# A change to a kernel

A Trainium2 kernel in Tile. Each change is traced through the code before it is run; then its result is given, and at the end why.

## The inputs

From the reference program:

~~~python
D_MODEL = 1024
BATCH = 1
SEQ = 256
DEPTH = 1
CHUNK = 64
Q_BLOCK = 128
HG_HEADS = 8
HG_DK = 128
HG_DV = D_MODEL // HG_HEADS
HG_KW = HG_HEADS * HG_DK
HG_VW = HG_HEADS * HG_DV
FOX_HEADS = 8
FOX_DH = 128
FOX_W = FOX_HEADS * FOX_DH
MEM_LEN = 256
MEM_HEADS = 4
MEM_DH = D_MODEL // MEM_HEADS
D_FF = 2816
N_BRANCH = 2
EPS = 1e-6
IN_SPLITS = [HG_KW, HG_KW, HG_VW, HG_VW, FOX_W, FOX_W, FOX_W, FOX_HEADS, N_BRANCH * D_MODEL]
IN_COLS = sum(IN_SPLITS)
IN_OFFSETS = list(np.cumsum(IN_SPLITS)[:-1])
kernel_name = "hgrn2_fox_macaron_sandwich_hybrid"
_drawn_inputs = setup_inputs
def setup_inputs(seed: int = 0) -> dict:
    key = jax.random.key(seed)
    ks = iter(jax.random.split(key, 40))
    f32 = jnp.float32
    def w(shape, fan_in):
        return jax.random.normal(next(ks), shape, f32) * (fan_in ** -0.5)
    def gain(shape):
        return 1.0 + 0.05 * jax.random.normal(next(ks), shape, f32)
    L, D = DEPTH, D_MODEL
    return {
        "x": jax.random.normal(next(ks), (BATCH, SEQ, D), f32),
        "mem": jax.random.normal(next(ks), (BATCH, MEM_LEN, D), f32),
        "ffn1_pre_g": gain((L, D)),
        "ffn1_w_in": w((L, D, 2 * D_FF), D),
        "ffn1_w_down": w((L, D_FF, D), D_FF),
        "ffn1_post_g": gain((L, D)),
        "mix_pre_g": gain((L, D)),
        "w_in": w((L, D, IN_COLS), D),
        "hg_lb_logits": 0.5 * jax.random.normal(next(ks), (L + 1, HG_HEADS, HG_DK), f32),
        "hg_norm_g": gain((L, HG_VW)),
        "fox_f_bias": 1.0 + 0.5 * jax.random.normal(next(ks), (L, FOX_HEADS), f32),
        "w_branch_a": w((L, HG_VW, D), HG_VW),
        "w_branch_b": w((L, FOX_W, D), FOX_W),
        "b_gate": 0.02 * jax.random.normal(next(ks), (L, N_BRANCH * D), f32),
        "w_out": w((L, D, D), D),
        "mix_post_g": gain((L, D)),
        "mem_pre_g": gain((L, D)),
        "mem_kv_g": gain((L, D)),
        "w_mq": w((L, D, D), D),
        "w_mkv": w((L, D, 2 * D), D),
        "w_mo": w((L, D, D), D),
        "mem_post_g": gain((L, D)),
        "ffn2_pre_g": gain((L, D)),
        "ffn2_w_in": w((L, D, 2 * D_FF), D),
        "ffn2_w_down": w((L, D_FF, D), D_FF),
        "ffn2_post_g": gain((L, D)),
    }
def setup_inputs(seed=0):
    import zlib
    import numpy as np
    out = dict(_drawn_inputs(seed))
    spreads = {}
    factors = {'b_gate': 8.0, 'ffn2_pre_g': 2.951, 'ffn2_post_g': 4.199}
    for name, (base, spread) in spreads.items():
        noise = np.random.default_rng([zlib.crc32(name.encode()), seed]).standard_normal(out[name].shape)
        drawn = base * np.exp(spread * noise) if base else spread * noise
        out[name] = __import__('jax').numpy.asarray(drawn.astype(out[name].dtype))
    for name, factor in factors.items():
        out[name] = (out[name] * factor).astype(out[name].dtype)
    return out
~~~

## The kernel

This version passes the check below.

~~~python
import math
from contextlib import ExitStack, contextmanager
import concourse.bass as bass
import concourse.tile as tile
from concourse import mybir
from concourse.masks import make_identity
from concourse._compat import with_exitstack
F32 = mybir.dt.float32
F32R = mybir.dt.float32r
I32 = mybir.dt.int32
AF = mybir.ActivationFunctionType
ALU = mybir.AluOpType
AX = mybir.AxisListType
P = 128
D = 1024
T = 256
KB = D // P
D_FF = 2816
FC = 256
NFF = D_FF // FC
EPS = 1e-6
BIG = 1e30
LEVELS = (0, 1, 2, 4, 8, 16, 32)
STAG = 3
WARM = 5
LATE = 18
_ORDER = [
    ("f1_in", 4 * NFF), ("f1_dn", 2 * NFF),
    ("q_a", 8), ("f_a", 8), ("i_a", 8), ("g_a", 8), ("q_b", 8), ("k_b", 8), ("v_b", 8),
    ("f_b", 1), ("gates", 16), ("br_a", 8), ("br_b", 8), ("w_out", 8),
    ("mk", 8), ("mv", 8), ("mq", 8), ("mo", 8),
    ("f2_in", 4 * NFF), ("f2_dn", 2 * NFF),
]
_AT = {}
_n = 0
for _name, _cnt in _ORDER:
    _AT[_name] = _n
    _n += _cnt
N_UNITS = _n
@with_exitstack
def block_kernel(ctx: ExitStack, tc: tile.TileContext, wts, x_in, xT_in, mem_in, memT_in, cols, rows, fbias, masks, out, dbg=None):
    nc = tc.nc
    V, S, G, PE = nc.vector, nc.scalar, nc.gpsimd, nc.tensor
    cp = ctx.enter_context(tc.tile_pool(name="consts", bufs=1))
    wp = ctx.enter_context(tc.tile_pool(name="weights", bufs=4))
    mp = ctx.enter_context(tc.tile_pool(name="data", bufs=21))
    sp = ctx.enter_context(tc.tile_pool(name="small", bufs=8))
    dp = ctx.enter_context(tc.tile_pool(name="dram", bufs=1, space=bass.MemoryType.DRAM))
    pp = ctx.enter_context(tc.tile_pool(name="psum", bufs=2, space=bass.MemoryType.PSUM))
    log = []
    def MM(*args, **kw):
        log.append(PE.matmul(*args, **kw).ins)
    @contextmanager
    def after(i):
        with tc.high_priority(), tc.issue_after(log[i]):
            yield
    count = [0]
    def nm(s):
        count[0] += 1
        return f"{s}_{count[0]}"
    def m4(shape, dt=F32, n="m"):
        return mp.tile(shape, dt, tag="m4", name=nm(n))
    def s1(n=1, dt=F32, name="s"):
        return sp.tile([P, n], dt, tag=f"s{n}", name=nm(name), bufs=16)
    def acc():
        return pp.tile([P, 512], F32, tag="acc", name=nm("acc"), bufs=4)
    def mm():
        return pp.tile([P, 512], F32, tag="mm", name=nm("mm"), bufs=2)
    def trp():
        return pp.tile([P, 512], F32, tag="tr", name=nm("tr"), bufs=2)
    cache = {}
    def unit(name, i, parts=1):
        u = _AT[name] + i
        if u not in cache:
            raw = wp.tile([P, D], F32, tag="raw", name=nm("raw"), bufs=4)
            hi = wp.tile([P, D], F32R, tag="hi", name=nm("hi"), bufs=8)
            lo = wp.tile([P, D], F32R, tag="lo", name=nm("lo"), bufs=8)
            for a in range(0, D, D // parts):
                cut = slice(a, a + D // parts)
                nc.sync.dma_start(raw[:, cut], wts[u][:, cut])
                S.copy(hi[:, cut], raw[:, cut])
                V.tensor_tensor(out=lo[:, cut], in0=raw[:, cut], in1=hi[:, cut].bitcast(F32), op=ALU.subtract)
            cache[u] = (hi, lo)
        return cache[u]
    def chunk(name, c):
        return [unit(name, 4 * c + i) for i in range(4)]
    def blk(units, kb):
        hi, lo = units[kb // 2]
        o = (kb % 2) * 512
        return hi[:, o : o + 512], lo[:, o : o + 512]
    def split(hi, lo, src):
        S.copy(hi, src)
        V.tensor_tensor(out=lo, in0=src, in1=hi.bitcast(F32), op=ALU.subtract)
    class Pair:
        def __init__(self, n=2):
            self.h, self.l = [], []
            for _ in range(n):
                self.more()
        def more(self):
            self.h.append(m4([P, 4, T], F32R, "hT"))
            self.l.append(m4([P, 4, T], F32R, "lT"))
        def hi(self, kb, a=0, b=T):
            return self.h[kb // 4][:, kb % 4, a:b]
        def lo(self, kb, a=0, b=T):
            return self.l[kb // 4][:, kb % 4, a:b]
    def proj_tok(ps, X, units, h):
        a, b = h * P, h * P + P
        for kb in range(KB):
            wh, wl = blk(units, kb)
            MM(ps, X.hi(kb, a, b), wh, start=(kb == 0), stop=False)
            MM(ps, X.hi(kb, a, b), wl, start=False, stop=False)
            MM(ps, X.lo(kb, a, b), wh, start=False, stop=(kb == KB - 1))
    def proj_col(ps, X, units, cb):
        a, b = cb * P, cb * P + P
        for kb in range(KB):
            wh, wl = blk(units, kb)
            MM(ps, wh[:, a:b], X.hi(kb), start=(kb == 0), stop=False)
            MM(ps, wh[:, a:b], X.lo(kb), start=False, stop=False)
            MM(ps, wl[:, a:b], X.hi(kb), start=False, stop=(kb == KB - 1))
    def proj_col2(X, units, cbs):
        ps = mm()
        for j, cb in enumerate(cbs):
            proj_col(ps[:, j * T : (j + 1) * T], X, units, cb)
        return ps.rearrange("p (c t) -> p c t", c=2)
    def proj_first(X, units, banks):
        outs = [bank()[:, :T] for bank in banks]
        for kb in range(KB):
            wh, wl = blk(units, kb)
            for cb in range(4):
                a, b = cb * P, cb * P + P
                MM(outs[cb], wh[:, a:b], X.hi(kb), start=(kb == 0), stop=False)
                MM(outs[cb], wh[:, a:b], X.lo(kb), start=False, stop=False)
                MM(outs[cb], wl[:, a:b], X.hi(kb), start=False, stop=(kb == KB - 1))
        return outs[:2], outs[2:]
    def bc(a, shape, dim):
        return a.unsqueeze(dim).to_broadcast(shape)
    ones = cp.tile([P, P], F32, name="ones")
    V.memset(ones, 1.0)
    ident = cp.tile([P, P], F32, name="ident")
    make_identity(nc, ident)
    warm = s1(name="warm")
    S.activation(warm, ones[:, 0:1], AF.Exp)
    wps = trp()
    for _ in range(WARM):
        MM(wps[:, :P], ones, ones, start=True, stop=True)
    cols_s = cp.tile([P, 80], F32, name="cols_s")
    S.dma_start(cols_s, cols)
    xs = cp.tile([P, 2, D], F32, name="xs")
    fb_s = cp.tile([8, 1], F32, name="fb_s")
    G.dma_start(fb_s, fbias)
    masks_s = cp.tile([P, len(LEVELS), 64], I32, name="masks_s")
    G.dma_start(masks_s, masks)
    junk = cp.tile([P, 512], F32, name="junk")
    G_F1, G_MIX, G_MEM, G_KV, G_F2, G_HG, C_LB, C_BG = 0, 8, 16, 24, 32, 40, 48, 64
    def rstd_of(s, scaled=True):
        v = s1(name="v")
        V.tensor_scalar(out=v, in0=s[:, 0:1], scalar1=s[:, 1:2], scalar2=D * EPS, op0=ALU.add, op1=ALU.add)
        y = s1(name="y")
        V.tensor_scalar(out=y.bitcast(I32), in0=v.bitcast(I32), scalar1=-0.5, scalar2=1597463007.0, op0=ALU.mult, op1=ALU.add)
        for c in (3.0, 12.0, 768.0):
            t = s1(name="t")
            V.scalar_tensor_tensor(out=t, in0=v, scalar=y, in1=y, op0=ALU.mult, op1=ALU.mult)
            y2 = s1(name="y")
            V.scalar_tensor_tensor(out=y2, in0=t, scalar=c, in1=y, op0=ALU.subtract, op1=ALU.mult)
            y = y2
        if not scaled:
            return y
        r = s1(name="rstd")
        V.tensor_scalar(out=r, in0=y, scalar1=-1.0 / 256.0, scalar2=None, op0=ALU.mult)
        return r
    def ssq(dst, src):
        S.activation(junk[:, : src.shape[-1]], src, AF.Square, accum_out=dst)
    def rstd_x(src):
        s = s1(2, name="ss2")
        for j in range(2):
            ssq(s[:, j : j + 1], src[j])
        return rstd_of(s)
    def x_halves(h):
        return [xs[:, h, 0:512], xs[:, h, 512:]]
    def row_of(r2):
        ps = trp()
        for h in range(2):
            dg = sp.tile([P, P], F32, tag="diag", name=nm("diag"), bufs=2)
            V.tensor_scalar(out=dg, in0=ident, scalar1=r2[h], scalar2=None, op0=ALU.mult)
            MM(ps[:, h * P : (h + 1) * P], ones, dg, start=True, stop=True)
        row = sp.tile([P, T], F32, tag="row", name=nm("row"), bufs=2)
        S.copy(row, ps[:, :T])
        return row
    def gain_split(X, kb, src, g, a=0, b=T):
        gs = cols_s[:, g + kb : g + kb + 1]
        S.activation(X.hi(kb, a, b), src, AF.Copy, scale=gs)
        V.scalar_tensor_tensor(out=X.lo(kb, a, b), in0=src, scalar=gs, in1=X.hi(kb, a, b).bitcast(F32), op0=ALU.mult, op1=ALU.subtract)
    def to_T(X, src, h, g):
        for q in range(2):
            ps = trp()
            for j in range(4):
                kb = 4 * q + j
                PE.transpose(ps[:, j * P : (j + 1) * P], src(kb), ident)
            for j in range(4):
                gain_split(X, 4 * q + j, ps[:, j * P : (j + 1) * P], g, h * P, h * P + P)
    def x_blocks(h):
        return lambda kb: xs[:, h, kb * P : (kb + 1) * P]
    def score_psum():
        return [p[:, a * T : (a + 1) * T] for p in (acc(), acc()) for a in range(2)]
    def load_row(i):
        r = m4([P, D], n="grow")
        nc.sync.dma_start(r, rows[i : i + 1, :].partition_broadcast(P) if False else rows[i].partition_broadcast(P))
        return r
    def post(ps, h, grow, factor=1.0):
        s = s1(2, name="ss2")
        ts = []
        for j in range(2):
            ssq(s[:, j : j + 1], ps[j])
            t = sp.tile([P, 512], F32, tag="z2", name=nm("post"), bufs=4)
            V.scalar_tensor_tensor(out=t, in0=ps[j], scalar=-factor / 256.0, in1=grow[:, j * 512 : (j + 1) * 512], op0=ALU.mult, op1=ALU.mult)
            ts.append(t)
        r = rstd_of(s, scaled=False)
        for t, xh in zip(ts, x_halves(h)):
            V.scalar_tensor_tensor(out=xh, in0=t, scalar=r, in1=xh, op0=ALU.mult, op1=ALU.add)
    def ffn(w_in, w_dn, X, r2, row, n_tok, i_row, first_half, second_half=None):
        acts = {}
        def scale_row(z, ps):
            if isinstance(ps, list):
                for i in range(2):
                    V.tensor_tensor(out=z[:, i], in0=ps[i], in1=row, op=ALU.mult)
            else:
                V.tensor_tensor(out=z, in0=ps, in1=bc(row, [P, 2, T], 1), op=ALU.mult)
        def act_tok(c, h):
            ps = mm()
            proj_tok(ps, X, chunk(w_in, c), h)
            sg = sp.tile([P, FC], F32, tag="sg", name=nm("sg"), bufs=2)
            S.activation(sg, ps[:, :FC], AF.Silu, scale=r2[h])
            a = sp.tile([P, FC], F32, tag="at", name=nm("at"), bufs=2)
            V.scalar_tensor_tensor(out=a, in0=ps[:, FC:], scalar=r2[h], in1=sg, op0=ALU.mult, op1=ALU.mult)
            return a
        def act_T(a, h, act):
            tr = trp()
            for j in range(2):
                PE.transpose(tr[:, j * P : (j + 1) * P], a[:, j * P : (j + 1) * P], ident)
            split(act[:, 0, :, h * P : (h + 1) * P], act[:, 1, :, h * P : (h + 1) * P], tr[:, :FC].rearrange("p (j t) -> p j t", j=2))
        def act_col(c, act, first=None):
            u = chunk(w_in, c)
            if first:
                pg, pu = proj_first(X, u, first)
            else:
                pg = proj_col2(X, u, (0, 1))
            z = m4([P, 2, 2, T], n="z")
            scale_row(z[:, 0], pg)
            S.activation(z[:, 0], z[:, 0], AF.Silu)
            if not first:
                pu = proj_col2(X, u, (2, 3))
            scale_row(z[:, 1], pu)
            V.tensor_tensor(out=z[:, 0], in0=z[:, 0], in1=z[:, 1], op=ALU.mult)
            split(act[:, 0], act[:, 1], z[:, 0])
        def down(c, h, n):
            act = acts[c]
            ns = slice(n * 512, (n + 1) * 512)
            o = accs[h][n]
            for j in range(2):
                wh, wl = unit(w_dn, 2 * c + j)
                ah = act[:, 0, j, h * P : (h + 1) * P]
                al = act[:, 1, j, h * P : (h + 1) * P]
                for i, (a, w) in enumerate(((ah, wh), (ah, wl), (al, wh))):
                    MM(o, a, w[:, ns], start=(c == 0 and j == 0 and i == 0), stop=(c == NFF - 1 and j == 1 and i == 2))
        late = None
        for c in range(n_tok):
            acts[c] = m4([P, 2, 2, T], F32R, "act")
        for h in range(2):
            m = len(log)
            for c in range(n_tok):
                n = len(log)
                ev = act_tok(c, h)
                if late:
                    with after(n + 9):
                        late()
                late = (lambda ev=ev, c=c, h=h: act_T(ev, h, acts[c]))
            if h == 0 and n_tok:
                second_half(m)
        accs = None
        done = 0
        if callable(row):
            row = row()
        for c in range(n_tok, NFF):
            acts[c] = m4([P, 2, 2, T], F32R, "act")
            n = len(log)
            act_col(c, acts[c], {0: [acc] * 4, 1: [mm, mm, trp, trp]}.get(c))
            if late:
                with after(n + 22):
                    late()
                late = None
            if c == 6:
                grow = load_row(i_row)
            if accs is None:
                accs = [[acc(), acc()], [acc(), acc()]]
            while done < min(c, NFF - STAG):
                for h in range(2):
                    for n in range(2):
                        down(done, h, n)
                done += 1
        for c in range(NFF - STAG, NFF):
            for n in range(2):
                down(c, 0, n)
        post(accs[0], 0, grow, 0.5)
        m = len(log)
        for n in range(2):
            for c in range(NFF - STAG, NFF):
                down(c, 1, n)
        first_half(m)
        post(accs[1], 1, grow, 0.5)
    X1 = Pair()
    for j in range(4):
        xT = sp.tile([P, 2, T], F32, tag="z2", name=nm("xT"), bufs=4)
        nc.sync.dma_start(xT, xT_in[:, 2 * j : 2 * j + 2, :])
        unit("f1_in", j, 2 if j == 0 else 1)
        for i in range(2):
            gain_split(X1, 2 * j + i, xT[:, i], G_F1)
    for h in range(2):
        nc.sync.dma_start(xs[:, h], x_in[:, h])
    r1 = [rstd_x(x_halves(h)) for h in range(2)]
    row1 = row_of(r1)
    lbv = cp.tile([P, 8], F32, name="lbv")
    olb = cp.tile([P, 8], F32, name="olb")
    l2 = cols_s[:, C_LB : C_LB + 16].rearrange("p (i h) -> p i h", i=2)
    lmx = s1(8, name="lmx")
    V.tensor_tensor(out=lmx, in0=l2[:, 0], in1=l2[:, 1], op=ALU.max)
    le = s1(16, name="le")
    V.tensor_tensor(out=le.rearrange("p (i h) -> p i h", i=2), in0=l2, in1=bc(lmx, [P, 2, 8], 1), op=ALU.subtract)
    S.activation(le, le, AF.Exp)
    lsum = s1(8, name="lsum")
    V.tensor_tensor(out=lsum, in0=le[:, 0:8], in1=le[:, 8:16], op=ALU.add)
    V.reciprocal(lsum, lsum)
    V.tensor_tensor(out=lbv, in0=le[:, 0:8], in1=lsum, op=ALU.mult)
    V.tensor_scalar(out=olb, in0=lbv, scalar1=-1.0, scalar2=1.0, op0=ALU.mult, op1=ALU.add)
    X2 = Pair()
    r2 = [None, None]
    def half(X, r, h, g, m, k=LATE):
        with after(m + k):
            to_T(X, x_blocks(h), h, g)
        r[h] = rstd_x(x_halves(h))
    ffn("f1_in", "f1_dn", X1, r1, row1, 0, 0, lambda m: half(X2, r2, 0, G_MIX, m))
    if dbg: nc.sync.dma_start(dbg["x1"], xs)
    iv = [m4([P, 2, 512], n="iv") for _ in range(2)]
    for h in range(2):
        m = len(log)
        for c in range(2):
            ps = mm()
            proj_tok(ps, X2, chunk("i_a", c), h)
            S.activation(iv[c][:, h, :], ps, AF.Copy, scale=r2[h])
        if h == 0:
            half(X2, r2, 1, G_MIX, m)
    row2 = row_of(r2)
    wh, wl = unit("f_b", 0)
    pf = mm()
    for kb in range(KB):
        ks = slice(kb * P, (kb + 1) * P)
        MM(pf[:, :T], wh[:, ks], X2.hi(kb), start=(kb == 0), stop=False)
        MM(pf[:, :T], wh[:, ks], X2.lo(kb), start=False, stop=False)
        MM(pf[:, :T], wl[:, ks], X2.hi(kb), start=False, stop=(kb == KB - 1))
    fz = sp.tile([8, T], F32, tag="fz", name="fz", bufs=1)
    fa = sp.tile([8, T], F32, tag="fa", name="fa", bufs=1)
    V.tensor_tensor(out=fz, in0=pf[0:8, :T], in1=row2[0:8], op=ALU.mult)
    V.tensor_scalar(out=fz, in0=fz, scalar1=fb_s, scalar2=None, op0=ALU.add)
    V.scalar_tensor_tensor(out=fa, in0=fz, scalar=-1.0, in1=fz, op0=ALU.mult, op1=ALU.max)
    S.activation(fa, fa, AF.Exp, scale=-1.0)
    S.activation(fa, fa, AF.Ln, bias=1.0)
    V.scalar_tensor_tensor(out=fa, in0=fz, scalar=0.0, in1=fa, op0=ALU.min, op1=ALU.subtract)
    cc = sp.tile([8, T], F32, tag="fz", name="cc", bufs=1)
    V.tensor_tensor_scan(out=cc, data0=ones[0:8, 0:1].to_broadcast([8, T]), data1=fa, initial=0.0, op0=ALU.mult, op1=ALU.add)
    cd = dp.tile([8, T], F32, name="cd")
    G.dma_start(cd, cc)
    fT, kT_, qT_ = [], [], []
    for c in range(2):
        u = chunk("f_a", c)
        f, k = m4([P, 4, T], n="f"), m4([P, 4, T], n="k")
        for j in range(2):
            js = slice(2 * j, 2 * j + 2)
            ps = proj_col2(X2, u, (2 * j, 2 * j + 1))
            V.tensor_tensor(out=f[:, js], in0=ps, in1=bc(row2, [P, 2, T], 1), op=ALU.mult)
            S.activation(f[:, js], f[:, js], AF.Sigmoid)
            for i in (2 * j, 2 * j + 1):
                hd = 4 * c + i
                V.tensor_scalar(out=f[:, i], in0=f[:, i], scalar1=olb[:, hd : hd + 1], scalar2=lbv[:, hd : hd + 1], op0=ALU.mult, op1=ALU.add)
        V.tensor_scalar(out=k, in0=f, scalar1=-1.0, scalar2=1.0, op0=ALU.mult, op1=ALU.add)
        fT.append(f)
        kT_.append(k)
    for c in range(2):
        u = chunk("q_a", c)
        q = m4([P, 4, T], n="q")
        for j in range(2):
            js = slice(2 * j, 2 * j + 2)
            ps = proj_col2(X2, u, (2 * j, 2 * j + 1))
            z = sp.tile([P, 2, T], F32, tag="z2", name=nm("z2"), bufs=4)
            V.tensor_tensor(out=z, in0=ps, in1=bc(row2, [P, 2, T], 1), op=ALU.mult)
            S.activation(q[:, js], z, AF.Sigmoid)
            V.tensor_tensor(out=q[:, js], in0=q[:, js], in1=z, op=ALU.mult)
        qT_.append(q)
    ATs, A128s = [None, None], [None, None]
    def odd_even(g, m):
        Qv = qT_[g].rearrange("p h t -> p (h t)").rearrange("p (a i m) -> p a i m", i=2, m=m)[:, :, 1]
        Kv = kT_[g].rearrange("p h t -> p (h t)").rearrange("p (a i m) -> p a i m", i=2, m=m)[:, :, 0]
        return Qv, Kv
    def recur(g):
        f, K, Q = fT[g], kT_[g], qT_[g]
        aux = m4([P, D], n="aux")
        ATd = aux[:, :512].rearrange("p (a t) -> p a t", t=64)
        T_odd = aux[:, 512:]
        T_even = sp.tile([P, T], F32, tag="tq", name=nm("tq"), bufs=2)
        G.memset(aux[:, :512], 0.0)
        AT = f.rearrange("p h t -> p (h t)").rearrange("p (h b t) -> p h b t", h=4, b=2)
        cur = f.rearrange("p h t -> p (h t)")
        for li, m in enumerate(LEVELS):
            ps = acc()
            for c in range(2):
                for i in range(4):
                    for b in range(2):
                        t0 = 128 * b + 64 * c
                        o = (i * 2 + b) * 64
                        MM(ps[64 * c : 64 * c + 64, o : o + 64], K[:, i, t0 : t0 + 64], Q[:, i, t0 : t0 + 64], start=True, stop=True)
            V.copy_predicated(ATd, bc(masks_s[:, li], [P, 8, 64], 1), ps.rearrange("p (a t) -> p a t", t=64))
            yield
            if m == 0:
                V.tensor_tensor(out=Q, in0=Q, in1=f, op=ALU.mult)
                continue
            n = D // (2 * m)
            Tv = cur[:, : 2 * n].rearrange("p (a i) -> p a i", i=2)
            Qv, Kv = odd_even(g, m)
            V.tensor_tensor(out=Qv, in0=Qv, in1=bc(Tv[:, :, 0], [P, n, m], 2), op=ALU.mult)
            V.tensor_tensor(out=Kv, in0=Kv, in1=bc(Tv[:, :, 1], [P, n, m], 2), op=ALU.mult)
            nxt = T_odd if li % 2 == 1 else T_even
            V.tensor_tensor(out=nxt[:, :n], in0=Tv[:, :, 0], in1=Tv[:, :, 1], op=ALU.mult)
            cur = nxt
            if m == 1:
                G.memset(AT[64:128, :, :, 0:64], 0.0)
        ATd4 = aux[:, :512].rearrange("p (h b t) -> p h b t", h=4, b=2)
        S.copy(AT[0:64, :, :, 0:64], ATd4[0:64])
        S.copy(AT[64:128, :, :, 64:128], ATd4[64:128])
        ps = acc()
        for i in range(4):
            for b in range(2):
                o = (i * 2 + b) * 64
                MM(ps[0:64, o : o + 64], K[:, i, 128 * b : 128 * b + 64], Q[:, i, 128 * b + 64 : 128 * b + 128], start=True, stop=True)
        S.copy(AT[0:64, :, :, 64:128], ps[0:64].rearrange("p (h b t) -> p h b t", h=4, b=2))
        yield
        n = D // 128
        Tv = cur[:, : 2 * n].rearrange("p (a i) -> p a i", i=2)
        Qv, Kv = odd_even(g, 64)
        V.tensor_tensor(out=Qv, in0=Qv, in1=bc(Tv[:, :, 0], [P, n, 64], 2), op=ALU.mult)
        V.tensor_tensor(out=Kv, in0=Kv, in1=bc(Tv[:, :, 1], [P, n, 64], 2), op=ALU.mult)
        ps = acc()
        for i in range(4):
            MM(ps[:, i * P : (i + 1) * P], K[:, i, 0:128], Q[:, i, 128:256], start=True, stop=True)
        A128 = aux[:, 512:].rearrange("p (h t) -> p h t", h=4)
        S.copy(A128, ps.rearrange("p (h t) -> p h t", h=4))
        ATs[g], A128s[g] = AT, A128
    both = [recur(0), recur(1)]
    while both:
        for r in list(both):
            if next(r, "end") == "end":
                both.remove(r)
    Gt = [m4([P, 2, 512], n="G") for _ in range(2)]
    for c in range(2):
        u = chunk("g_a", c)
        for h in range(2):
            ps = mm()
            proj_tok(ps, X2, u, h)
            sg = sp.tile([P, 512], F32, tag="z2", name=nm("z2"), bufs=4)
            S.activation(sg, ps, AF.Sigmoid, scale=r2[h])
            V.scalar_tensor_tensor(out=Gt[c][:, h, :], in0=ps, scalar=r2[h], in1=sg, op0=ALU.mult, op1=ALU.mult)
    kb_, qb_, vb_ = [], [], []
    for c in range(2):
        for name, lst, sc in (("k_b", kb_, 1.0), ("q_b", qb_, 1.0 / math.sqrt(128.0))):
            u = chunk(name, c)
            t = m4([P, 4, T], n=name)
            for j in range(2):
                ps = proj_col2(X2, u, (2 * j, 2 * j + 1))
                for i in range(2):
                    V.scalar_tensor_tensor(out=t[:, 2 * j + i], in0=ps[:, i], scalar=sc, in1=row2, op0=ALU.mult, op1=ALU.mult)
            lst.append(t)
    OA = Pair()
    for h in range(2):
        ps = [acc(), acc()]
        for hd in range(8):
            g, i = hd // 4, hd % 4
            isl = slice(i * P, (i + 1) * P)
            o = ps[g][:, isl]
            MM(o, ATs[g][:, i, h, :], iv[g][:, h, isl], start=True, stop=(h == 0))
            if h == 1:
                MM(o, A128s[g][:, i, :], iv[g][:, 0, isl], start=False, stop=True)
        r = rstd_x(ps)
        for j in range(2):
            V.scalar_tensor_tensor(out=Gt[j][:, h, :], in0=ps[j], scalar=r, in1=Gt[j][:, h, :], op0=ALU.mult, op1=ALU.mult)
    cbc = m4([P, 8, P], n="cbc")
    G.dma_start(cbc, cd[:, 0:P].partition_broadcast(P))
    cbm = []
    for g in range(2):
        t = m4([P, 4, T], n="cbm")
        G.dma_start(t, cd[4 * g : 4 * g + 4, :].partition_broadcast(P))
        tv = t.rearrange("p h (b s) -> p (h b) s", b=2)
        G.affine_select(out=tv, in_=tv, pattern=[[0, 8], [-1, P]], compare_op=ALU.is_ge, fill=BIG, base=0, channel_multiplier=1)
        cbm.append(t)
    ct = s1(16, name="ct")
    pc = trp()
    for h in range(2):
        PE.transpose(pc[:, h * 8 : h * 8 + 8], cc[:, h * P : (h + 1) * P], ident[0:8, 0:8])
    V.tensor_copy(ct, pc[:, :16])
    ps_, pT0s, pT1s = {}, [], []
    def fox_scores(g):
        k, q = kb_[g], qb_[g]
        for h in range(2):
            ns = P * (h + 1)
            if h == 0:
                pv = trp().rearrange("p (i s) -> p i s", i=4)
                pv = [pv[:, i] for i in range(4)]
                p = sp.tile([P, 4, P], F32, tag="z2", name=nm("p0"), bufs=4)
            else:
                pv = score_psum()
                p = m4([P, 4, T], n="p1")
            mx, sm = s1(4, name="mx"), s1(4, name="sm")
            for i in range(4):
                MM(pv[i], q[:, i, h * P : (h + 1) * P], k[:, i, :ns], start=True, stop=True)
            for i in range(4):
                hd = 4 * g + i
                c1 = ct[:, h * 8 + hd : h * 8 + hd + 1]
                if h == 1:
                    V.scalar_tensor_tensor(out=p[:, i, 0:P], in0=pv[i][:, 0:P], scalar=c1, in1=cbc[:, hd], op0=ALU.add, op1=ALU.subtract)
                ds_ = slice(h * P, (h + 1) * P)
                V.scalar_tensor_tensor(out=p[:, i, ds_], in0=pv[i][:, ds_], scalar=c1, in1=cbm[g][:, i, ds_], op0=ALU.add, op1=ALU.subtract)
            V.tensor_reduce(out=mx, in_=p, axis=AX.X, op=ALU.max, negate=True)
            for i in range(4):
                S.activation(p[:, i], p[:, i], AF.Exp, bias=mx[:, i : i + 1], accum_out=sm[:, i : i + 1])
            V.reciprocal(sm, sm)
            V.tensor_tensor(out=p, in0=p, in1=bc(sm, [P, 4, ns], 2), op=ALU.mult)
            ps_[g, h] = p
    def fox_pT(g):
        pT0 = m4([P, 4, T], n="pT0")
        pT1 = sp.tile([P, 4, P], F32, tag="pT1", name=nm("pT1"), bufs=1)
        for h in range(2):
            for b in range(h + 1):
                tr = trp()
                for i in range(4):
                    PE.transpose(tr[:, i * P : (i + 1) * P], ps_[g, h][:, i, b * P : (b + 1) * P], ident)
                trv = tr.rearrange("p (i s) -> p i s", i=4)
                if b == 0:
                    S.copy(pT0[:, :, h * P : (h + 1) * P], trv)
                else:
                    V.tensor_copy(pT1, trv)
        pT0s.append(pT0)
        pT1s.append(pT1)
    OB = Pair(0)
    def fox_out(g):
        v, pT0, pT1 = vb_[g], pT0s[g], pT1s[g]
        OB.more()
        for j in range(2):
            po = acc()
            for a in range(2):
                i = 2 * j + a
                isl = slice(i * P, (i + 1) * P)
                MM(po[:, a * T : (a + 1) * T], v[:, 0, isl], pT0[:, i], start=True, stop=False)
                MM(po[:, a * T + P : (a + 1) * T], v[:, 1, isl], pT1[:, i], start=False, stop=True)
            i2 = slice(2 * j, 2 * j + 2)
            split(OB.h[g][:, i2], OB.l[g][:, i2], po.rearrange("p (a t) -> p a t", a=2))
    fox_scores(0)
    fox_scores(1)
    for c in range(2):
        u = chunk("v_b", c)
        t = m4([P, 2, 512], n="v_b")
        for h in range(2):
            ps = mm()
            proj_tok(ps, X2, u, h)
            S.activation(t[:, h, :], ps, AF.Copy, scale=r2[h])
        vb_.append(t)
    for h in range(2):
        with after(len(log) - 20 * (2 - h)):
            to_T(OA, lambda kb: Gt[kb // 4][:, h, (kb % 4) * P : (kb % 4 + 1) * P], h, G_HG)
    for g in range(2):
        fox_pT(g)
        fox_out(g)
    memT_s = [m4([P, 4, T], n="memT") for _ in range(2)]
    for j in range(2):
        nc.sync.dma_start(memT_s[j], memT_in[:, 4 * j : 4 * j + 4, :])
    M = Pair()
    for kb in range(KB):
        gain_split(M, kb, memT_s[kb // 4][:, kb % 4, :], G_KV)
    rm = []
    for h in range(2):
        ms = m4([P, D], n="ms")
        nc.sync.dma_start(ms, mem_in[:, h])
        rm.append(rstd_x([ms[:, 0:512], ms[:, 512:]]))
    zs = []
    for c in range(4):
        u = chunk("gates", c)
        z = m4([P, 4, T], n="zg")
        for j in range(2):
            ps = proj_col2(X2, u, (2 * j, 2 * j + 1))
            V.tensor_tensor(out=z[:, 2 * j : 2 * j + 2], in0=ps, in1=bc(row2, [P, 2, T], 1), op=ALU.mult)
        zs.append(z)
    for c in (0, 2, 1, 3):
        for i in range(4):
            bcol = C_BG + 4 * c + i
            S.activation(zs[c][:, i], zs[c][:, i], AF.Sigmoid, bias=cols_s[:, bcol : bcol + 1])
    g2 = load_row(1)
    Y = Pair()
    for c in range(2):
        ua, ub = chunk("br_a", c), chunk("br_b", c)
        for j in range(2):
            js = slice(2 * j, 2 * j + 2)
            za, zb = zs[c][:, js], zs[2 + c][:, js]
            pa = proj_col2(OA, ua, (2 * j, 2 * j + 1))
            V.tensor_tensor(out=za, in0=pa, in1=za, op=ALU.mult)
            pb = proj_col2(OB, ub, (2 * j, 2 * j + 1))
            V.tensor_tensor(out=zb, in0=pb, in1=zb, op=ALU.mult)
            V.tensor_tensor(out=za, in0=za, in1=zb, op=ALU.add)
            split(Y.h[c][:, js], Y.l[c][:, js], za)
    def rows_proj(ps, X, name, h, kbs):
        a, b = h * P, h * P + P
        for n in range(2):
            ns = slice(n * 512, (n + 1) * 512)
            for kb in kbs:
                wh, wl = unit(name, kb)
                for i, (xx, w) in enumerate(((X.hi(kb, a, b), wh), (X.hi(kb, a, b), wl), (X.lo(kb, a, b), wh))):
                    MM(ps[n], xx, w[:, ns], start=(kb == 0 and i == 0), stop=(kb == KB - 1 and i == 2))
    X3 = Pair()
    r3 = [None, None]
    po = [[acc(), acc()], [acc(), acc()]]
    for h in range(2):
        rows_proj(po[h], Y, "w_out", h, range(0, 4))
    rowm = row_of(rm)
    rows_proj(po[0], Y, "w_out", 0, range(4, 8))
    post(po[0], 0, g2)
    m = len(log)
    rows_proj(po[1], Y, "w_out", 1, range(4, 8))
    half(X3, r3, 0, G_MEM, m)
    post(po[1], 1, g2)
    KM, QM, VM = Pair(0), Pair(0), Pair(0)
    m = len(log)
    for c in range(2):
        u = chunk("mk", c)
        KM.more()
        for j in range(2):
            js = slice(2 * j, 2 * j + 2)
            ps = proj_col2(M, u, (2 * j, 2 * j + 1))
            t = sp.tile([P, 2, T], F32, tag="z2", name=nm("km"), bufs=4)
            V.tensor_tensor(out=t, in0=ps, in1=bc(rowm, [P, 2, T], 1), op=ALU.mult)
            split(KM.h[c][:, js], KM.l[c][:, js], t)
        if c == 0:
            half(X3, r3, 1, G_MEM, m, 2 * LATE)
    for c in range(2):
        u = chunk("mq", c)
        QM.more()
        for j in range(2):
            js = slice(2 * j, 2 * j + 2)
            ps = proj_col2(X3, u, (2 * j, 2 * j + 1))
            split(QM.h[c][:, js], QM.l[c][:, js], ps)
    def mem_v(c):
        u = chunk("mv", c)
        VM.more()
        for h in range(2):
            ps = mm()
            proj_tok(ps, M, u, h)
            vh = VM.h[c].rearrange("p a t -> p (a t)")[:, h * 512 : (h + 1) * 512]
            vl = VM.l[c].rearrange("p a t -> p (a t)")[:, h * 512 : (h + 1) * 512]
            S.activation(vh, ps, AF.Copy, scale=rm[h])
            V.scalar_tensor_tensor(out=vl, in0=ps, scalar=rm[h], in1=vh.bitcast(F32), op0=ALU.mult, op1=ALU.subtract)
    mem_v(0)
    pT = Pair()
    for h in range(2):
        a, b = h * P, (h + 1) * P
        sc = s1(name="sc")
        V.tensor_scalar(out=sc, in0=r3[h], scalar1=1.0 / 16.0, scalar2=None, op0=ALU.mult)
        pv = score_psum()
        for i in range(4):
            for j in range(2):
                kb = 2 * i + j
                MM(pv[i], QM.hi(kb, a, b), KM.hi(kb), start=(j == 0), stop=False)
                MM(pv[i], QM.hi(kb, a, b), KM.lo(kb), start=False, stop=False)
                MM(pv[i], QM.lo(kb, a, b), KM.hi(kb), start=False, stop=(j == 1))
        mx, sm = s1(4, name="mx"), s1(4, name="sm")
        for i in range(4):
            V.tensor_reduce(out=mx[:, i : i + 1], in_=pv[i], axis=AX.X, op=ALU.max, negate=True)
        V.tensor_scalar(out=mx, in0=mx, scalar1=sc, scalar2=None, op0=ALU.mult)
        p = m4([P, 4, T], n="pm")
        for i in range(4):
            S.activation(p[:, i], pv[i], AF.Exp, bias=mx[:, i : i + 1], scale=sc, accum_out=sm[:, i : i + 1])
        V.reciprocal(sm, sm)
        V.tensor_tensor(out=p, in0=p, in1=bc(sm, [P, 4, T], 2), op=ALU.mult)
        for sb in range(2):
            tr = trp()
            for i in range(4):
                PE.transpose(tr[:, i * P : (i + 1) * P], p[:, i, sb * P : (sb + 1) * P], ident)
            split(pT.h[sb][:, :, a:b], pT.l[sb][:, :, a:b], tr.rearrange("p (i s) -> p i s", i=4))
    mem_v(1)
    g3 = load_row(2)
    AO = Pair()
    for i in range(4):
        ps = trp()
        for j in range(2):
            o = ps[:, j * T : (j + 1) * T]
            for sb in range(2):
                n = sb * 512 + (2 * (i % 2) + j) * P
                vh = VM.h[i // 2][:, n // T, n % T : n % T + P]
                vl = VM.l[i // 2][:, n // T, n % T : n % T + P]
                MM(o, vh, pT.h[sb][:, i], start=(sb == 0), stop=False)
                MM(o, vl, pT.h[sb][:, i], start=False, stop=False)
                MM(o, vh, pT.l[sb][:, i], start=False, stop=(sb == 1))
        i2 = slice(2 * (i % 2), 2 * (i % 2) + 2)
        split(AO.h[i // 2][:, i2], AO.l[i // 2][:, i2], ps.rearrange("p (a t) -> p a t", a=2))
    X4 = Pair()
    r4 = [None, None]
    po = [[acc(), acc()], [acc(), acc()]]
    for h in range(2):
        m = len(log)
        rows_proj(po[h], AO, "mo", h, range(0, 4))
        rows_proj(po[h], AO, "mo", h, range(4, 8))
        if h == 1:
            half(X4, r4, 0, G_F2, m)
        post(po[h], h, g3)
    if dbg: nc.sync.dma_start(dbg["x3"], xs)
    def store(h):
        for j, xh in enumerate(x_halves(h)):
            nc.sync.dma_start(out[h * P : (h + 1) * P, j * 512 : (j + 1) * 512], xh)
    def second(m):
        half(X4, r4, 1, G_F2, m)
    ffn("f2_in", "f2_dn", X4, r4, lambda: row_of(r4), 2, 3, lambda m: store(0), second)
    store(1)
def _layout(inputs):
    import numpy as np
    a = {k: np.asarray(v) for k, v in inputs.items()}
    f32 = np.float32
    def by_cols(w):
        n = w.shape[1] // 512
        return w.reshape(4, 2, P, n, 512).transpose(3, 0, 2, 1, 4).reshape(n * 4, P, D)
    def ff_cols(w):
        w = w.reshape(4, 2, P, 2, NFF, FC).transpose(4, 0, 2, 1, 3, 5)
        return w.reshape(NFF * 4, P, D)
    def by_rows(w):
        return w.reshape(-1, P, D)
    wi = a["w_in"][0]
    names = ("q_a", "f_a", "i_a", "g_a", "q_b", "k_b", "v_b")
    parts = {n: by_cols(wi[:, i * D : (i + 1) * D]) for i, n in enumerate(names)}
    fb = np.zeros((KB, P, P), f32)
    fb[:, :, :8] = wi[:, 7 * D : 7 * D + 8].reshape(KB, P, 8)
    parts["f_b"] = fb.transpose(1, 0, 2).reshape(1, P, D)
    parts["gates"] = by_cols(wi[:, 7 * D + 8 :])
    parts["br_a"] = by_cols(a["w_branch_a"][0])
    parts["br_b"] = by_cols(a["w_branch_b"][0])
    parts["w_out"] = by_rows(a["w_out"][0])
    parts["mk"] = by_cols(a["w_mkv"][0][:, :D])
    parts["mv"] = by_cols(a["w_mkv"][0][:, D:])
    parts["mq"] = by_cols(a["w_mq"][0])
    parts["mo"] = by_rows(a["w_mo"][0])
    for f in ("1", "2"):
        parts[f"f{f}_in"] = ff_cols(a[f"ffn{f}_w_in"][0])
        parts[f"f{f}_dn"] = by_rows(a[f"ffn{f}_w_down"][0])
    wts = np.concatenate([parts[n] for n, _ in _ORDER], axis=0)
    def nat(x):
        return x[0].reshape(2, P, D).transpose(1, 0, 2)
    def tra(x):
        return x[0].T.reshape(KB, P, T).transpose(1, 0, 2)
    def col(v):
        return v.reshape(-1, P).T
    cols = np.concatenate(
        [col(a[n][0]) for n in ("ffn1_pre_g", "mix_pre_g", "mem_pre_g", "mem_kv_g", "ffn2_pre_g", "hg_norm_g")]
        + [a["hg_lb_logits"].reshape(16, P).T, col(a["b_gate"][0])],
        axis=1,
    )
    rows = np.stack([a[n][0] for n in ("ffn1_post_g", "mix_post_g", "mem_post_g", "ffn2_post_g")])
    s = np.arange(P)[:, None] % 64
    t = np.arange(64)[None, :]
    masks = np.stack(
        [((s == t) if m == 0 else ((s // m) % 2 == 0) & (t // m == s // m + 1)).astype(np.int32) for m in LEVELS], axis=1
    )
    r = {
        "wts": wts, "x": nat(a["x"]), "xT": tra(a["x"]), "mem": nat(a["mem"]), "memT": tra(a["mem"]),
        "cols": cols, "rows": rows, "fbias": a["fox_f_bias"][0].reshape(8, 1), "masks": masks,
    }
    return {k: np.ascontiguousarray(v) for k, v in r.items()}
def kernel(**inputs):
    import concourse.bacc as _bacc
    from concourse.bass_utils import run_bass_kernel_spmd as _run
    nc = _bacc.Bacc("TRN2", target_bir_lowering=False, num_devices=1)
    arrays, args = {}, []
    for name, a in _layout(inputs).items():
        arrays[f"in_{name}_dram"] = a
        args.append(nc.dram_tensor(f"in_{name}_dram", a.shape, mybir.dt.from_np(a.dtype), kind="ExternalInput").ap())
    args.append(nc.dram_tensor("out_0_dram", (T, D), F32, kind="ExternalOutput").ap())
    with tile.TileContext(nc) as tc:
        block_kernel(tc, *args)
    r = _run(nc, [arrays], core_ids=[0])
    return r.results[0]["out_0_dram"].reshape(1, T, D)
~~~

## The check

Each version is built for the chip and then run in the instruction-level simulator with its race detector on. The run must end, and the outputs must be finite and agree with the reference within bounds. A version can fail by a data race, a semaphore race, a deadlock, NaN or inf, wrong values, a read of memory that it has not written, or a refusal by the build. The simulator fills memory that was never written with NaN and refuses most reads of bytes that still belong to an earlier tile. Tile gives a tile its slot at its first write; tiles of one tag take their slots in the order in which the code first writes them, while other ready work may be reordered; a deadlock over slots is found when the kernel is built.

## Change 1, to the kernel above

~~~diff
--- before.py
+++ after.py
@@ -43,7 +43,7 @@
     V, S, G, PE = nc.vector, nc.scalar, nc.gpsimd, nc.tensor
     cp = ctx.enter_context(tc.tile_pool(name="consts", bufs=1))
     wp = ctx.enter_context(tc.tile_pool(name="weights", bufs=4))
-    mp = ctx.enter_context(tc.tile_pool(name="data", bufs=21))
+    mp = ctx.enter_context(tc.tile_pool(name="data", bufs=18))
     sp = ctx.enter_context(tc.tile_pool(name="small", bufs=8))
     dp = ctx.enter_context(tc.tile_pool(name="dram", bufs=1, space=bass.MemoryType.DRAM))
     pp = ctx.enter_context(tc.tile_pool(name="psum", bufs=2, space=bass.MemoryType.PSUM))
@@ -285,7 +285,7 @@
             n = len(log)
             act_col(c, acts[c], {0: [acc] * 4, 1: [mm, mm, trp, trp]}.get(c))
             if late:
-                with after(n + 22):
+                with after(n + 27):
                     late()
                 late = None
             if c == 6:
@@ -347,7 +347,7 @@
             proj_tok(ps, X2, chunk("i_a", c), h)
             S.activation(iv[c][:, h, :], ps, AF.Copy, scale=r2[h])
         if h == 0:
-            half(X2, r2, 1, G_MIX, m)
+            half(X2, r2, 1, G_MIX, m, 22)
     row2 = row_of(r2)
     wh, wl = unit("f_b", 0)
     pf = mm()
@@ -643,7 +643,7 @@
             V.tensor_tensor(out=t, in0=ps, in1=bc(rowm, [P, 2, T], 1), op=ALU.mult)
             split(KM.h[c][:, js], KM.l[c][:, js], t)
         if c == 0:
-            half(X3, r3, 1, G_MEM, m, 2 * LATE)
+            half(X3, r3, 1, G_MEM, m, 46)
     for c in range(2):
         u = chunk("mq", c)
         QM.more()
~~~

### Trace

1. The diff, in order.
 - Pool `data`: `bufs=21` becomes 18. `m4` gives no `bufs` of its own, so tag `m4` has 18 slots of 4 KiB per partition.
 - `ffn`: the anchor of `late()` moves from log entry n+22 to n+27. It touches tag `tr` and an act tile.
 - `i_a` loop: half 1 of X2 is anchored at m+22 instead of m+18.
 - `mk` loop: half 1 of X3 is anchored at m+46 instead of m+36.

2. Are the anchors inside the log? `act_col` logs 4 column blocks × 8 kb × 3 = 96 matmuls, so n+27 exists. One `i_a` half logs 2 × 24 = 48, so m+22 exists. `mk` with c=0 logs 96, so m+46 exists. Each block is traced after those matmuls are logged, so each edge points to an earlier-traced PE instruction.

3. Can a moved anchor break data? In `ffn`, `late` transposes `at` data of chunk 1, half 1, into `acts[1]`. Its reader is `down(1, ...)`, traced later. `act_col(2)` gets `None` from the bank dictionary, so it uses `mm` and leaves `tr` alone. In the `i_a` loop the h=0 matmuls read X2 columns 0..127 while half 1 writes 128..255, and the h=1 matmuls come after the transposes in the code. `mk` reads M and never X3. Tile tracks these accesses, so the anchors change timing only.

4. SBUF space: the pool shrinks by 3 × 4 KiB, so capacity is not in question.

5. Are 18 `m4` slots enough? First trips: X1 holds 4. At c=10 of the first `ffn`, acts 8, 9 and 10 are live with one `z` and `grow`: 4+3+1+1 = 9. X2 (4) follows once X1 is finished. This part closes.

6. Mixer: X2 4, `iv` 2, `f`/`k` 4, `q` 2 and `aux` 2 give 14. After `recur`, `k` and `q` are done: X2 4, iv 2, f 2 (as AT), aux 2 = 10. `Gt` adds 2 and `kb_`/`qb_` add 4, making 16. The OA tiles are declared here, but their first write is in `to_T(OA, ...)`, so they hold no slot yet. After the recurrence outputs 10 remain. `cbc` and two `cbm` bring 13, and `p1` brings 14. This stretch fits in 18.

7. After both `fox_scores` calls: X2 4, Gt 2, p1 2 = 8. v_b 2 makes 10, and OA 4 makes 14. Gt then leaves, giving 12. Each group of `fox_pT`/`fox_out` peaks at 14. At the end X2 4 + OA 4 + OB 4 = 12 remain.

8. Memory inputs: `memT_s` takes 2 (14), M.h[0] and M.l[0] make 16, `memT_s[0]` ends after kb=3 (15), M.h[1] and M.l[1] make 17, and `memT_s[1]` ends (16). Each `ms` is temporary, so one or two fit in 18. Standing set: X2 4, OA 4, OB 4, M 4 = 16.

9. Gates: `z = m4([P, 4, T], n="zg")` runs for c=0..3, appended to `zs`. z0 takes slot 17 and z1 slot 18. For c=2 the first write is `V.tensor_tensor(out=z[:, 2 * j : 2 * j + 2], in0=ps, ...)`. Which slot can it get?
 - X2: still read by `proj_col2(X2, u, ...)` at c=3.
 - OA and OB: read by `br_a` and `br_b`, which combine with `zs[c]` and `zs[2 + c]`.
 - M: read by `mk` and `mv`, after Y and `w_out`.
 - z0 and z1: first consumed as `za`, in an add with `zb` from z2 or z3.
 No slot is free.

10. Could c=3's matmuls finish early and free X2? They go to tag `mm` with `bufs=2`. The c=2 projections for j=0 and j=1 fill both buffers, and each is evacuated only by the write into z2. The c=3 j=0 bank therefore waits for z2, z2 waits for a slot, and the X2 slots wait for c=3. That is a cycle.

11. Could reordering avoid it? First writes within one tag follow code order, so M precedes z0..z3 and z2 precedes Y. Releasing OA or OB needs both branches done, whose last matmuls need `mm` banks traced after the gates. Releasing M needs still later work. No order opens a slot.

12. Count against the old constant: the gates need 16+4 = 20, within 21. Later, `g2` with OA, OB, M and zs makes 17 once X2 is gone, and Y's first two tiles make 19. The old value covers the peak of 20; 18 does not.

13. Weighing: the anchor moves are harmless. The slot shortage at z2 holds on every schedule and is met at build time, before any value is computed. The forecast is a deadlock over `m4` slots.

Verdict before the run: it deadlocks (chance of passing: 2 in 100).

### Result

The version deadlocked.

~~~text
DeadlockException: Deadlock detected!
Tile zg_732_4724 (needed by I-4774, InstTensorTensor from kernel.py::595) is waiting for a slot of tag 'm4' of pool 'data' (bufs=18); all of that tag's slots are held by hT_50_215, hT_52_217, hT_559_3921, hT_561_3923, hT_649_4328, hT_658_4364, hT_664_4384, hT_666_4386, lT_51_216, lT_53_218, lT_560_3922, lT_562_3924, lT_650_4329, lT_659_4365, lT_665_4385, lT_667_4387, zg_702_4474, zg_717_4599.
Tile mm_748_4850 (needed by I-4851, InstMatmult from kernel.py::52) is waiting for a slot of tag 'mm' of pool 'psum' (bufs=2); all of that tag's slots are held by mm_733_4725, mm_734_4775.
Tile hi_768_4997 (needed by I-5000, InstTensorCopy from kernel.py::81) is waiting for a slot of tag 'hi' of pool 'weights' (bufs=8); all of that tag's slots are held by hi_736_4826, hi_739_4832, hi_742_4838, hi_745_4844, hi_756_4973, hi_759_4979, hi_762_4985, hi_765_4991.
Tile raw_783_5226 (needed by I-5229, InstDMACopy from kernel.py::80) is waiting for a slot of tag 'raw' of pool 'weights' (bufs=4); all of that tag's slots are held by raw_767_4996, raw_770_5002, raw_773_5008, raw_776_5014.
If the tiles on a line above must be live at the same time, raise bufs= for their tag or give some of them another tag.
  line 786, in kernel: with tile.TileContext(nc) as tc:
~~~

## Trying a fix

Steps 8 to 11 found it: in the message zg_732 waits on tag m4, and the 18 holders are sixteen hT/lT tiles plus zg_702 and zg_717. bufs=18 set it off. Loading M after Y removes four holders; moving it only past the gates would leave Y needing 19.

~~~diff
--- before.py
+++ after.py
@@ -576,15 +576,4 @@
         fox_pT(g)
         fox_out(g)
-    memT_s = [m4([P, 4, T], n="memT") for _ in range(2)]
-    for j in range(2):
-        nc.sync.dma_start(memT_s[j], memT_in[:, 4 * j : 4 * j + 4, :])
-    M = Pair()
-    for kb in range(KB):
-        gain_split(M, kb, memT_s[kb // 4][:, kb % 4, :], G_KV)
-    rm = []
-    for h in range(2):
-        ms = m4([P, D], n="ms")
-        nc.sync.dma_start(ms, mem_in[:, h])
-        rm.append(rstd_x([ms[:, 0:512], ms[:, 512:]]))
     zs = []
     for c in range(4):
@@ -612,4 +601,15 @@
             V.tensor_tensor(out=za, in0=za, in1=zb, op=ALU.add)
             split(Y.h[c][:, js], Y.l[c][:, js], za)
+    memT_s = [m4([P, 4, T], n="memT") for _ in range(2)]
+    for j in range(2):
+        nc.sync.dma_start(memT_s[j], memT_in[:, 4 * j : 4 * j + 4, :])
+    M = Pair()
+    for kb in range(KB):
+        gain_split(M, kb, memT_s[kb // 4][:, kb % 4, :], G_KV)
+    rm = []
+    for h in range(2):
+        ms = m4([P, D], n="ms")
+        nc.sync.dma_start(ms, mem_in[:, h])
+        rm.append(rstd_x([ms[:, 0:512], ms[:, 512:]]))
     def rows_proj(ps, X, name, h, kbs):
         a, b = h * P, h * P + P
~~~

The gates now need X2, OA, OB and z, 16 slots; g2 makes 17, and X2 leaves before Y must grow. M is read first in mk, rm first in row_of(rm), both still later. The tightest later place is memory attention: M 4, KM 4, QM 4, VM 2 and pT 4 fill all 18, and the second pm waits for KM and QM, which the already possible h=1 score matmuls release. A pass is expected. Chance of passing: 88 in 100.

The patched version passed the check.

The pass confirms the patch as a whole: 18 slots and all three moved anchors build and run together. The patched version was not run on a chip. It cures the fault, since the gates no longer start with four slots of M held. What it gives up is filling M ahead of the gates. Another place to mend is the `bufs` value, at the price of that part of the change. The try's 19 for Y is a count in code order, not a need. The products and the add of c=0, j=1 need no Y slot, so `zs[2]` can be read for the last time and hand its slot to `Y.l[0]`. Loading M only past the gates could therefore fit in 18 (not run).

## Why change 1 failed

The deciding rule is under "The check": a tile takes its slot at its first write, and a deadlock over slots is found when the kernel is built. Before the change, `bufs=21` protected these lines: z2 and z3 got slots without waiting for X2. The patched version has that protection at 18 slots, because M's first write comes after Y's.

On a chip. The build stops while the instructions are being ordered, so no program exists and nothing reaches a chip.

The trace in hindsight. Steps 9 and 10 decided it, and their conclusions hold. In step 9, "first consumed as `za`, in an add" is false: the in-place sigmoid and the product with `pa` read z0 and z1 before the add. They keep their slots past those reads, so the count stands.

Step 11, "Releasing OA or OB needs both branches done": false. OA is read by `br_a` only and OB by `br_b` only. The conclusion stands, since each still needs `mm` banks.

Step 12, "the gates need 16+4 = 20": false as a need. The least is 19. Once z2 has a slot, both c=3 projections fit the two `mm` banks, X2's last reads end, and z3 can take one of its slots (19 not run).

Steps 2 and 3 called the moved anchors harmless. The patched version keeps all three and passes, which agrees with them.

To carry over. When `bufs` of a shared tag is lowered, list the tiles still to be read at each point where a new tile is first written. Check whether the reads that would free a slot wait for that first write, directly or through another tag, as here through PSUM banks that only that write can empty. A tile filled long before its first reader can be filled later instead.
